# A change to a kernel

A Trainium2 kernel in Tile. Each change is traced through the code before it is run; then its result is given, and at the end why.

## The inputs

From the reference program:

~~~python
D_MODEL = 1024
BATCH = 1
SEQ = 1024
DEPTH = 1
DEC_BATCH = 8
DEC_SEQ = 4
PAST_LEN = 8192
PAGE_SIZE = 128
D_LRU = D_MODEL // 2
LRU_BLOCKS = 8
LRU_BW = D_LRU // LRU_BLOCKS
CONV_W = 4
LRU_C = 8.0
D_RWKV = D_MODEL - D_LRU
RWKV_HEAD = 64
RWKV_HEADS = D_RWKV // RWKV_HEAD
R_DECAY = 64
R_ICLR = 64
R_GATE = 128
D_MIX = D_LRU + D_RWKV
RWKV_PROJ_W = 3 * D_RWKV + R_DECAY + R_ICLR + R_GATE
IN_W = 2 * D_LRU + RWKV_PROJ_W
D_FF = 256 * ((8 * D_MODEL // 3 + 255) // 256)
N_MOD = 9
NORM_EPS = 1e-6
GN_EPS = 64e-5
L2_EPS = 1e-12
kernel_name = "hybrid_rglru_rwkv7_adaln_step"
~~~

The reference program's inputs, by name, type and shape:

~~~text
x_prompt: float32 [1, 1024, 1024]
x_sample: float32 [8, 4, 1024]
c_prompt: float32 [1, 1024]
c_sample: float32 [8, 1024]
state_lru_conv: float32 [1, 8, 3, 512]
state_lru_h: float32 [1, 8, 512]
state_rwkv_shift: float32 [1, 8, 1792]
state_rwkv_wkv: float32 [1, 8, 8, 64, 64]
w_ada: float32 [1, 1024, 9216]
b_ada: float32 [1, 9216]
ffn1_norm: float32 [1, 1024]
ffn1_w_gate: float32 [1, 1024, 2816]
ffn1_w_up: float32 [1, 1024, 2816]
ffn1_w_down: float32 [1, 2816, 1024]
mix_norm: float32 [1, 1024]
w_in: float32 [1, 1024, 2816]
w_out: float32 [1, 1024, 1024]
lru_conv_w: float32 [1, 4, 512]
lru_conv_b: float32 [1, 512]
lru_wx: float32 [1, 8, 64, 64]
lru_bx: float32 [1, 512]
lru_wa: float32 [1, 8, 64, 64]
lru_ba: float32 [1, 512]
lru_lambda: float32 [1, 512]
rwkv_mu: float32 [1, 1792]
rwkv_w0: float32 [1, 512]
rwkv_w2: float32 [1, 64, 512]
rwkv_a0: float32 [1, 512]
rwkv_a2: float32 [1, 64, 512]
rwkv_g2: float32 [1, 128, 512]
rwkv_k_k: float32 [1, 512]
rwkv_k_a: float32 [1, 512]
rwkv_r_k: float32 [1, 8, 64]
rwkv_ln_w: float32 [1, 512]
rwkv_ln_b: float32 [1, 512]
ffn2_norm: float32 [1, 1024]
ffn2_w_gate: float32 [1, 1024, 2816]
ffn2_w_up: float32 [1, 1024, 2816]
ffn2_w_down: float32 [1, 2816, 1024]
final_norm: float32 [1024]
~~~

## The kernel

This version passes the check below. Parts that the changes do not touch are left out, as marked.

~~~python
import numpy as np
from contextlib import ExitStack
import concourse.bass as bass
import concourse.tile as tile
from concourse import mybir
F32 = mybir.dt.float32
F32R = mybir.dt.float32r
AF = mybir.ActivationFunctionType
ALU = mybir.AluOpType
PSUM = bass.MemoryType.PSUM
D, NP, NB, TS = 1024, 1024, 8, 4
T = NP + NB * TS
KD = D // 128
DFF = 2816
NH = DFF // 128
C0 = 352
# ... lines 17 to 23 stand in the diff
L2_EPS = 1e-12
V_N1, V_NM, V_N2, V_NF = 72, 80, 88, 96
V_CW, V_CB, V_BX, V_BA, V_LAM = 104, 120, 124, 128, 132
V_MU, V_W0, V_A0, V_KK, V_KA, V_RK, V_LNW, V_LNB = 136, 150, 154, 158, 162, 166, 170, 174
def trunk(tc, a):
    nc = tc.nc
    es = ExitStack()
    const = es.enter_context(tc.tile_pool(name="const", bufs=1, reuse_waits="tile"))
    W_, PL_, m = {}, {}, {}
    def split(raw, hi, lo):
        nc.scalar.activation(hi, raw, AF.Copy)
        nc.vector.tensor_tensor(lo, raw, hi.bitcast(F32), op=ALU.subtract)
    def weight(src):
        r = W_["r"].tile([128, 1024], F32, tag="wr", name="wr")
        nc.sync.dma_start(r, src)
        h = W_["s"].tile([128, 1024], F32R, tag="wh", name="wh")
        l = W_["s"].tile([128, 1024], F32R, tag="wl", name="wl")
        split(r, h, l)
        return h, l
    def mm3(ps, parts):
        n = len(parts)
        for i, (wh, wl, xh, xl) in enumerate(parts):
            nc.tensor.matmul(ps, wh, xl, start=(i == 0), stop=False)
            nc.tensor.matmul(ps, wl, xh, start=False, stop=False)
            nc.tensor.matmul(ps, wh, xh, start=False, stop=(i == n - 1))
    vec = const.tile([128, 178], F32, name="vec")
    nc.sync.dma_start(vec, a["vec"])
    cT = const.tile([128, KD, 32], F32, name="cT")
    nc.vector.memset(cT, 0.0)
    ctr = const.tile([128, KD, 9], F32, name="ctr")
# ... lines 54 to 62 left out
    hp = es.enter_context(tc.tile_pool(name="hp", bufs=1, reuse_waits="tile"))
    mod = const.tile([128, 72, 9], F32, name="mod")
    E = const.tile([128, 9], F32, name="E")
    nc.vector.tensor_tensor(E, ident[:, 0:9], ident[:, 32:41], op=ALU.add)
    nc.vector.tensor_tensor(E, E, ident[:, 64:73], op=ALU.add)
    nc.vector.tensor_tensor(E, E, ident[:, 96:105], op=ALU.add)
    def ada(b, pp, sp):
        t0, st = (b, KD) if b < KD else (2 * b, 1)
        ps = pp.tile([128, 256], F32, tag="sm", name="adaps")
# ... lines 72 to 79 left out
        r = sp.tile([128, 256], F32, tag="adar", name="adar")
        nc.scalar.activation(r, ps, AF.Copy)
        pt = pp.tile([128, 2, 9], F32, tag="sm", name="adat")
# ... lines 83 to 90 left out
    def rstd_of(ci, pp, sp):
        c, n = CH[ci]
        acc = sp.tile([128, n], F32, tag="t", name="nacc")
        for k in range(KD):
            if k == 0:
                nc.scalar.activation(acc, x[:, 0, c:c + n], AF.Square)
            else:
                sq = sp.tile([128, n], F32, tag="t", name="nsq")
                nc.scalar.activation(sq, x[:, k, c:c + n], AF.Square)
                nc.vector.tensor_tensor(acc, acc, sq, op=ALU.add)
        ps = pp.tile([128, n], F32, tag="sm", name="nps")
        nc.tensor.matmul(ps, ones, acc, start=True, stop=True)
        sd = sp.tile([128, n], F32, tag="t", name="nsd")
        nc.scalar.activation(sd, ps, AF.Sqrt, bias=eps)
        rs = sp.tile([128, n], F32, tag="rs", name="nrs")
        nc.vector.reciprocal(rs, sd)
        return rs
    def norm(k, ci, rs, sc, i_sh, hh, hl, sp):
        c, n = CH[ci]
        np_ = n if ci < 2 else PL
        t = sp.tile([128, n], F32, tag="t", name="nt")
        sh = mod[:, 8 * i_sh + k, :]
        nc.vector.scalar_tensor_tensor(t[:, 0:np_], x[:, k, c:c + np_], sc[:, k, 0:1], rs[:, 0:np_],
                                       op0=ALU.mult, op1=ALU.mult)
        nc.scalar.activation(hh[:, k, c:c + np_], t[:, 0:np_], AF.Identity, bias=sh[:, 0:1])
        nc.vector.scalar_tensor_tensor(hl[:, k, c:c + np_], t[:, 0:np_], sh[:, 0:1],
                                       hh[:, k, c:c + np_].bitcast(F32), op0=ALU.add, op1=ALU.subtract)
        if np_ < n:
            ts = t[:, np_:n]
            tk = ts.rearrange("p (b s) -> p b s", b=NB)
            nc.vector.tensor_tensor(ts, x[:, k, NP:T], rs[:, np_:n], op=ALU.mult)
            nc.vector.tensor_tensor(tk, tk, sc[:, k, 1:9].unsqueeze(2).to_broadcast([128, NB, TS]), op=ALU.mult)
            nc.vector.tensor_tensor(tk, tk, sh[:, 1:9].unsqueeze(2).to_broadcast([128, NB, TS]), op=ALU.add)
            nc.scalar.activation(hh[:, k, NP:T], ts, AF.Copy)
            nc.vector.tensor_tensor(hl[:, k, NP:T], ts, hh[:, k, NP:T].bitcast(F32), op=ALU.subtract)
    def acc_x(ps, ci, ob, g, gs):
        c, n = CH[ci]
        np_ = n if ci < 2 else PL
        nc.vector.scalar_tensor_tensor(x[:, ob, c:c + np_], ps[:, 0:np_], g[:, ob, 0:1], x[:, ob, c:c + np_],
                                       op0=ALU.mult, op1=ALU.add)
        if np_ < n:
            sv = sacc[:, ob, :].rearrange("p (b s) -> p b s", b=NB)
            nc.vector.tensor_tensor(sacc[:, ob, :], ps[:, np_:n], sacc[:, ob, :], op=ALU.add)
    sacc = const.tile([128, KD, 32], F32, name="sacc")
    def add_samples(g):
        for ob in range(KD):
            sv = sacc[:, ob, :].rearrange("p (b s) -> p b s", b=NB)
            nc.vector.tensor_tensor(sv, sv, g[:, ob, 1:9].unsqueeze(2).to_broadcast([128, NB, TS]), op=ALU.mult)
# ... lines 139 to 146 stand in the diff
                next(bg, None)
                wu = weight(a[pre + "_w_up"][m])
                next(bg, None)
                fh = hid.tile([128, T], F32R, tag="fh", name="fh")
                fl = hid.tile([128, T], F32R, tag="fl", name="fl")
                hid_t.append((fh, fl))
                for ci, (c, n) in enumerate(CH):
                    pg = pp.tile([128, n], F32, tag="mm", name="pg")
                    pu = pp.tile([128, n], F32, tag="mm", name="pu")
                    for ps, w in ((pg, wg), (pu, wu)):
                        mm3(ps, [(w[0][:, 128 * k:128 * k + 128], w[1][:, 128 * k:128 * k + 128],
                                  hh[:, k, c:c + n], hl[:, k, c:c + n]) for k in range(KD)])
                    sg = sp.tile([128, n], F32, tag="t", name="sg")
                    nc.scalar.activation(sg, pg, AF.Silu)
                    hf = sp.tile([128, n], F32, tag="t", name="hf")
                    nc.vector.tensor_tensor(hf, pu, sg, op=ALU.mult)
                    split(hf, fh[:, c:c + n], fl[:, c:c + n])
            wd = []
            for m in ms:
                wd.append(weight(a[pre + "_w_down"][m]))
                next(bg, None)
            last = ms[-1] == NH - 1
            jobs = [(ob, ci) for ci in range(3) for ob in range(KD)]
            for ob, ci in jobs:
                c, n = CH[ci]
                ps = pp.tile([128, n], F32, tag="mm", name="pd")
                mm3(ps, [(wd[j][0][:, 128 * ob:128 * ob + 128], wd[j][1][:, 128 * ob:128 * ob + 128],
# ... lines 174 to 180 stand in the diff
    dAR = dram.tile([4, 128, 2, T], F32, name="dar")
    dBV = dram.tile([4, 128, T], F32, name="dbv")
    dT = dram.tile([4, 2, NP, 32], F32, name="dt")
    dTs = [[dram.tile([32 * 32 + 64], F32, name=f"dts{h}{p}") for p in range(2)] for h in range(4)]
    def smp(ap, w=TS):
        return ap.rearrange("p (b s) -> p b s", s=w)
    def chk(ap, w=32):
        return ap.rearrange("p (c s) -> p c s", s=w)
    def mixer_consts():
        m = {}
        w2 = PL_['mc'].tile([128, 512], F32, name="w2a2")
        nc.sync.dma_start(w2, a["w2a2"])
        m["w2"] = w2
        g2 = PL_['mc'].tile([128, 512], F32, name="g2w")
        nc.sync.dma_start(g2, a["g2"])
        m["g2"] = g2
        for n, sh in (("cmask", [128, 64]), ("smask", [32, 64]), ("bmask", [128, NB]), ("shiftT", [128, 14, NB]),
                      ("convT", [128, 4, NB, 3]), ("h0T", [128, 4, NB])):
            m[n] = PL_['mc'].tile(sh, F32, name=n)
            nc.sync.dma_start(m[n], a[n])
        rst = PL_['mc'].tile([128, T], mybir.dt.bfloat16, name="rst")
        nc.vector.memset(rst, 1.0)
        nc.vector.memset(rst[:, 0:NP:32], 0.0)
        nc.vector.memset(rst[:, NP:T:TS], 0.0)
        m["rst"] = rst
        bo = PL_['mc'].tile([128, 128], F32, name="bo")
# ... lines 207 to 210 left out
        hv = PL_['mc'].tile([128, 178], F32, name="hv")
        nc.vector.tensor_scalar(hv, vec, 0.5, None, op0=ALU.mult)
        m["hv"] = hv
        om = PL_['mc'].tile([128, 14], F32, name="om")
        nc.vector.tensor_scalar(om, vec[:, V_MU:V_MU + 14], -1.0, 1.0, op0=ALU.mult, op1=ALU.add)
        m["om"] = om
        oka = PL_['mc'].tile([128, 4], F32, name="oka")
        nc.vector.tensor_scalar(oka, hv[:, V_KA:V_KA + 4], -1.0, 1.0, op0=ALU.mult, op1=ALU.add)
        m["oka"] = oka
        m["shO"] = PL_['mc'].tile([128, 14, 9], F32, name="shO")
        m["cvO"] = PL_['mc'].tile([128, 4, 9, 3], F32, name="cvO")
        m["hO"] = PL_['mc'].tile([128, 4, 9], F32, name="hO")
        m["pc"] = PL_['mc'].tile([128, NC, 4], F32, name="pc")
        m["pcs"] = PL_['mc'].tile([128, 4, NB], F32, name="pcs")
        e2 = PL_['mc'].tile([128, 1], F32, name="gneps")
# ... lines 226 to 228 left out
        t = [PL_['mc'].tile([128, 4], F32, name=f"spt{i}") for i in range(5)]
# ... lines 230 to 248 left out
            w = PL_['mc'].tile([128, 4, 128], F32, name=n)
# ... lines 250 to 257 left out
        for ci, (c, n) in enumerate(CH):
            ps = P.tile([128, n], F32, tag="mm", name="pj")
# ... lines 260 to 276 left out
        for ci, c, n, ps in proj(wi):
# ... lines 278 to 285 left out
    def rwkv_prep(hp_, wa):
# ... lines 287 to 289 left out
        for ci, (c, n) in enumerate(CH):
# ... lines 291 to 306 left out
        nc.vector.tensor_copy(m["pcs"][:, hp_, :].unsqueeze(2), Ps[:, :, 4:5])
# ... lines 308 to 310 left out
        rn = PL_['sm_'].tile([128, 9, 2], F32, tag="rn", name="rn")
# ... lines 312 to 331 left out
        AR = ARt()
# ... lines 333 to 345 left out
        for s0 in (0, 4, 8):
            ns, nch = (4, 4) if s0 < 8 else (1, 1)
            n = 32 * nch
            for par in range(2):
                pg = P.tile([128, 8, 64], F32, tag="q", name="pgm")
                for s in range(ns):
                    for kb, src in ((0, kt), (1, bt)):
                        for c in range(nch):
                            t0 = 128 * (s0 + s) + 32 * c
# ... lines 355 to 357 left out
                gm = PL_['sm_'].tile([128, 8, 64], F32, tag="gm", name="gm")
# ... lines 359 to 366 left out
        rk = PL_['sm_'].tile([128, 128], F32, tag="rk", name="rk")
        nc.vector.tensor_scalar(rk, m["bo"], col(vec, V_RK), None, op0=ALU.mult)
        v_ = shifted(8 + hp_, 16 + hp_)
        bv = S("bv")
        for ci, (c, n) in enumerate(CH):
# ... lines 372 to 375 left out
        for s in range(9):
            n = 128 if s < 8 else 32
            pt = P.tile([128, 3, 128], F32, tag="q", name="ptr")
            for j, src in enumerate((kt, bt, v_)):
                nc.tensor.transpose(pt[0:n, j, :], src[:, 128 * s:128 * s + n], ident)
            kb = PL_['sm_'].tile([128, 2, 3, 64], F32, tag="kbv", name="kbv")
            nc.scalar.activation(kb[0:n].rearrange("p a j v -> p j a v"), pt[0:n].rearrange("p j (a v) -> p j a v", a=2), AF.Copy)
            nc.sync.dma_start(dKBV[hp_, 128 * s:128 * s + n], kb[0:n].rearrange("p a j v -> p a (j v)"))
    def inverse(b):
        M = S("Mt", 1024).rearrange("p (s t) -> p s t", t=32)
        Tt = S("Tt", 1024)
        tmp = S("tm", 1024)
        T3 = Tt.rearrange("p (s t) -> p s t", t=32)
        for h2 in range(2):
            for par in range(2):
                q = 32 * (2 * h2 + par)
                nc.sync.dma_start(M[q:q + 32], dG[2 * b + h2, par].rearrange("(c s) f -> c s f", s=32)[:, :, 64:96])
        nc.vector.memset(Tt, 0.0)
        nc.vector.memset(Tt[:, 0:1024:33], 1.0)
        for t in range(1, 32):
            tv = tmp[:, 0:t * t].rearrange("p (i j) -> p i j", j=t)
            nc.vector.tensor_tensor(tv, T3[:, 0:t, 0:t], M[:, 0:t, t].unsqueeze(1).to_broadcast([128, t, t]), op=ALU.mult)
            nc.vector.tensor_reduce(T3[:, 0:t, t:t + 1], tv, axis=mybir.AxisListType.X, op=ALU.add)
        for h2 in range(2):
            for par in range(2):
                q = 32 * (2 * h2 + par)
                nc.sync.dma_start(dT[2 * b + h2, par].rearrange("(c s) t -> c s t", s=32), T3[q:q + 32])
    def diag4(flat, off, pitch):
        w = 4 * pitch + 4
        return flat[off:off + NB * w].rearrange("(b x) -> b x", x=w)[:, 0:4 * pitch].rearrange("b (s y) -> b s y", y=pitch)[:, :, 0:4]
    def inverse_s():
        z = PL_['sm_'].tile([32, 32], F32, tag="zs", name="zs")
        nc.vector.memset(z, 0.0)
        M = PL_['sm_'].tile([64, 4, 4], F32, tag="Ms", name="Ms")
        Tt = PL_['sm_'].tile([64, 4, 4], F32, tag="Tts", name="Tts")
        tmp = PL_['sm_'].tile([64, 4, 4], F32, tag="tms", name="tms")
        for h in range(4):
            for par in range(2):
                q = 16 * h + 8 * par
                nc.sync.dma_start(dTs[h][par][0:1024].rearrange("(s f) -> s f", f=32), z)
                nc.sync.dma_start(M[q:q + 8], diag4(dGs[h][par], 64, 128))
        nc.vector.memset(Tt, 0.0)
        nc.vector.memset(Tt.rearrange("p s t -> p (s t)")[:, 0:16:5], 1.0)
        for t in range(1, 4):
            tv = tmp[:, 0:t, 0:t]
            nc.vector.tensor_tensor(tv, Tt[:, 0:t, 0:t], M[:, 0:t, t].unsqueeze(1).to_broadcast([64, t, t]), op=ALU.mult)
            nc.vector.tensor_reduce(Tt[:, 0:t, t:t + 1], tv, axis=mybir.AxisListType.X, op=ALU.add)
        for h in range(4):
            for par in range(2):
                q = 16 * h + 8 * par
                nc.sync.dma_start(diag4(dTs[h][par], 0, 32), Tt[q:q + 8])
    QS = [(q, q // 2, q % 2, slice(32 * q, 32 * q + 32)) for q in range(4)]
    def vterm(ps, gm, kb, stop):
        for g2 in range(2):
            for q, par, g1, qs in QS:
                nc.tensor.matmul(ps[qs, g2, :], gm[qs, g2, 0:32], kb[qs, g2, 128:192], start=(g2 == 0), stop=stop and g2 == 1,
                                 tile_position=(32 * q, 32 * q))
    def sterm(ps, ar, j, St, t0, stop):
        for g2 in range(2):
            for q, par, g1, qs in QS:
                v = slice(64 * par, 64 * par + 64)
                nc.tensor.matmul(ps[qs, g2, :], ar[v, 2 * g2 + g1, j, t0:t0 + 32], St[v, 2 * g2 + g1, :],
                                 start=False, stop=stop and g2 == 1, tile_position=(64 * par, 32 * q))
    def uterm(ps, tt, W):
        for g2 in range(2):
            for q, par, g1, qs in QS:
                nc.tensor.matmul(ps[qs, g2, :], tt[qs, g2, :], W[qs, g2, :], start=True, stop=True, tile_position=(32 * q, 32 * q))
    def yterm(ps, gm, kb, U, j, start, stop):
        for g2 in range(2):
            for q, par, g1, qs in QS:
# ... lines 446 to 452 stand in the diff
            kbt = PL_['rg'].tile([128, 4, 2, 192], F32, tag="ckb", name="ckb")
            gmt = PL_['rg'].tile([128, 4, 2, 128], F32, tag="cgm", name="cgm")
            ttt = PL_['rg'].tile([128, 4, 2, 32], F32, tag="ctt", name="ctt")
            for g in range(4):
                nc.sync.dma_start(ar[:, g], dAR[g, :, :, 128 * s:128 * s + 128])
            for q, par, g1, qs in QS:
                for c in range(4):
                    t0 = 128 * s + 32 * c
# ... lines 461 to 487 stand in the diff
                yterm(py[:, c], gm, kb, U, 0, c == 0, False)
                sterm(py[:, c], ar, 1, St, 32 * c, False)
                yterm(py[:, c], gm, kb, U, 1, False, c == 3)
# ... lines 491 to 497 stand in the diff
        nc.vector.tensor_reduce(mu[:, 0:nh].unsqueeze(2), py, axis=mybir.AxisListType.X, op=ALU.add)
        nc.vector.tensor_scalar(mu[:, 0:nh], mu[:, 0:nh], 1.0 / 64, None, op0=ALU.mult)
        yc = PL_['gn_'].tile([128, 8, 64], F32, tag="yc", name="yc")
        nc.vector.tensor_tensor(yc[:, 0:nh], py, mu[:, 0:nh].unsqueeze(2).to_broadcast([128, nh, 64]), op=ALU.subtract)
        sq = PL_['gn_'].tile([128, 8, 64], F32, tag="ysq", name="ysq")
        nc.scalar.activation(sq[:, 0:nh], yc[:, 0:nh], AF.Square)
        va = PL_['sm_'].tile([128, 8], F32, tag="gva", name="gva")
        nc.vector.tensor_reduce(va[:, 0:nh].unsqueeze(2), sq[:, 0:nh], axis=mybir.AxisListType.X, op=ALU.add)
        nc.scalar.activation(va[:, 0:nh], va[:, 0:nh], AF.Sqrt, scale=1.0 / 64, bias=m["gneps"])
        nc.vector.reciprocal(va[:, 0:nh], va[:, 0:nh])
        nc.vector.tensor_tensor(yc[:, 0:nh], yc[:, 0:nh], va[:, 0:nh].unsqueeze(2).to_broadcast([128, nh, 64]), op=ALU.mult)
        pt = P.tile([128, nch, 4, 32], F32, tag="q", name="ptY")
        for c in range(nch):
            nc.tensor.transpose(pt[:, c, :, :].rearrange("p a b -> p (a b)"), yc[:, 2 * c:2 * c + 2, :].rearrange("p a b -> p (a b)"), ident)
        bv = PL_['gn_'].tile([128, 4, 128], F32, tag="bvl", name="bvl")
        for g2 in range(2):
# ... lines 514 to 533 stand in the diff
            for g2 in range(2):
                g = 2 * g2 + g1
                nc.sync.dma_start(kb[qs, g2], dKBV[g, NP:T, par])
                nc.sync.dma_start(gm[qs, g2], dGs[g][par][0:4096].rearrange("(s f) -> s f", f=128))
                nc.sync.dma_start(tt[qs, g2], dTs[g][par][0:1024].rearrange("(s f) -> s f", f=32))
        bm = m["bmask"].unsqueeze(2).to_broadcast([128, NB, 64])
        def from_state(j, ps_small):
            out = PL_['rs_'].tile([128, 2, 64], F32, tag="sW", name="sW")
            nc.vector.tensor_copy(out, ps_small)
            for g2 in range(2):
                ps = P.tile([128, NB, 64], F32, tag="q", name="psS")
# ... lines 545 to 574 stand in the diff
            for l in range(2):
                g = 2 * g2 + l
                ps = P.tile([128, NB, 64], F32, tag="q", name="psN")
                for j in range(2):
                    for q, par, g1, qs in QS:
                        if g1 == l:
# ... lines 581 to 589 stand in the diff
        Rs = smp(R[:, 3 + NP:3 + NP + 56], 7)
        nc.vector.memset(R[:, 0:3], 0.0)
        nc.vector.tensor_copy(Rs[:, :, 0:3], m["convT"][:, f])
        for ci, c, n, ps in proj(f):
            evac_pad(R, 3, ps, ci, c, n)
        nc.vector.tensor_copy(m["cvO"][:, f, 0, :], R[:, NP:NP + 3])
        nc.vector.tensor_copy(m["cvO"][:, f, 1:9, :], Rs[:, :, 4:7])
        xc = S("xc")
        for j in (3, 0, 1, 2):
            w = vec[:, V_CW + 4 * j + f:V_CW + 4 * j + f + 1]
            for out, src in ((xc[:, 0:NP], R[:, j:j + NP]), (smp(xc[:, NP:T]), Rs[:, :, j:j + 4])):
                if j == 3:
                    nc.scalar.activation(out, src, AF.Identity, scale=w, bias=col(V_CB))
                else:
                    nc.vector.scalar_tensor_tensor(out, src, w, out, op0=ALU.mult, op1=ALU.add)
        gx, ga = S("gx"), S("ga")
        for ci, (c, n) in enumerate(CH):
            for w, dst, vb in ((m["wg"][0], gx, V_BX), (m["wg"][1], ga, V_BA)):
                ps = P.tile([128, n], F32, tag="q", name="pgl")
                nc.tensor.matmul(ps, w[:, f, :], xc[:, c:c + n], start=True, stop=True)
                nc.scalar.activation(dst[:, c:c + n], ps, AF.Sigmoid, bias=col(vb))
        th = S("th")
        nc.scalar.activation(th, ga, AF.Tanh, scale=m["sp4"][:, f:f + 1])
        nc.scalar.activation(ga, ga, AF.Exp, scale=m["nsp8"][:, f:f + 1])
        nc.scalar.activation(th, th, AF.Sqrt)
        nc.vector.scalar_tensor_tensor(th, ga, 1.0, th, op0=ALU.add, op1=ALU.mult)
        nc.vector.tensor_tensor(gx, gx, xc, op=ALU.mult)
        nc.vector.tensor_tensor(gx, gx, th, op=ALU.mult)
        a0, b0 = smp(ga[:, NP:T])[:, :, 0:1], smp(gx[:, NP:T])[:, :, 0:1]
        t = PL_['sm_'].tile([128, NB, 1], F32, tag="lt", name="lt")
        nc.vector.tensor_tensor(t, a0, m["h0T"][:, f].unsqueeze(2), op=ALU.mult)
        nc.vector.tensor_tensor(b0, b0, t, op=ALU.add)
        nc.vector.memset(a0, 0.0)
        h = S("h")
        nc.vector.tensor_tensor_scan(h, ga, gx, 0.0, ALU.mult, ALU.add)
        nc.vector.tensor_copy(m["hO"][:, f, 0:1], h[:, NP - 1:NP])
        nc.vector.tensor_copy(m["hO"][:, f, 1:9].unsqueeze(2), smp(h[:, NP:T])[:, :, 3:4])
        ge = S("xc")
        for ci, c, n, ps in proj(4 + f):
            nc.scalar.activation(ge[:, c:c + n], ps, AF.Gelu_apprx_tanh)
        y = S("y")
        nc.vector.tensor_tensor(y, h, ge, op=ALU.mult)
        return y
    def w_out(half):
        for og in range(2):
            W = []
            for kp in range(2):
                r = W_['r'].tile([128, 2, 512], F32, tag="wr", name="wor")
                k0 = 4 * half + 2 * kp
                nc.sync.dma_start(r, a["w_out"][k0:k0 + 2].rearrange("k p o -> p k o")[:, :, 512 * og:512 * og + 512])
                hi = W_['s'].tile([128, 2, 512], F32R, tag="wh", name="woh")
                lo = W_['s'].tile([128, 2, 512], F32R, tag="wl", name="wol")
                split(r, hi, lo)
                W += [(hi[:, j], lo[:, j], k0 + j) for j in range(2)]
            for ci, (c, n) in enumerate(CH):
# ... lines 645 to 651 stand in the diff
        def __init__(self, pool, bufs):
            self.pool, self.bufs = pool, bufs
        def tile(self, shape, dt, tag, name):
            return self.pool.tile(shape, dt, tag=tag, name=name, bufs=self.bufs[tag])
    def opened(ph, name, bufs, **kw):
        return Pool(ph.enter_context(tc.tile_pool(name=name, bufs=1, **kw, reuse_waits="tile")), bufs)
    def h_tiles(n):
        return (hp.tile([128, KD, T], F32R, tag="hh", name="hh" + n), hp.tile([128, KD, T], F32R, tag="hl", name="hl" + n))
    xT = a["xT"].rearrange("(k p) t -> p k t", p=128)
    sc1 = const.tile([128, KD, 9], F32, name="sc1")
    sc2 = const.tile([128, KD, 9], F32, name="sc2")
    sc3 = const.tile([128, KD, 9], F32, name="sc3")
    g1c = const.tile([128, KD, 9], F32, name="g1c")
    g3c = const.tile([128, KD, 9], F32, name="g3c")
# ... lines 666 to 675 stand in the diff
        x = xp.tile([128, KD, T], F32, tag="x", name="x")
        P = opened(ph, "pp", {"mm": 6, "sm": 2}, space=PSUM)
        hid, sp = ffn_pools(ph)
        for (c, n) in CH:
            nc.sync.dma_start(x[:, :, c:c + n], xT[:, :, c:c + n])
        hh, hl = h_tiles("1")
        rs = [rstd_of(ci, P, sp) for ci in range(3)]
        for k in range(KD):
            for _ in ada(k, P, sp):
                pass
            coeff(sc1, 1, k, V_N1)
            for ci in range(3):
                norm(k, ci, rs[ci], sc1, 0, hh, hl, sp)
        def rest():
            for b in range(KD, 36):
                yield from ada(b, P, sp)
                if b == 11:
                    nc.scalar.activation(g1c, mod[:, 16:24, :], AF.Copy, scale=0.5)
        bg = rest()
        ffn("ffn1", hh, hl, g1c, P, sp, hid, bg=bg)
        for _ in bg:
            pass
        for k in range(KD):
            coeff(sc2, 4, k, V_NM)
# ... lines 700 to 717 stand in the diff
                return sl.tile([128, n], F32, "s", name)
            def ARt():
                return sl.tile([128, 2, T], F32, "AR", "AR")
            xw = shifted(12, 20)
            wa = sl.tile([128, T], F32, "wa", "wa")
            nc.scalar.activation(wa[0:64], xw[0:64], AF.Tanh)
# ... lines 724 to 765 stand in the diff
        for ci in range(3):
            r = rstd_of(ci, P, sp)
            for k in range(KD):
                norm(k, ci, r, sc3, 6, hh, hl, sp)
        ffn("ffn2", hh, hl, g3c, P, sp, hid)
        yT = a["yT"].rearrange("(k p) t -> p k t", p=128)
        for ci, (c, n) in enumerate(CH):
            r = rstd_of(ci, P, sp)
            for k in range(KD):
# ... lines 775 to 780 stand in the diff
    L = {}
    xt = np.concatenate([f("x_prompt").reshape(NP, D), f("x_sample").reshape(NB * TS, D)], 0)
    L["xT"] = xt.T
    c = np.concatenate([f("c_prompt"), f("c_sample")], 0)
    L["cT"] = c.T.reshape(KD, 128, 9).transpose(1, 0, 2)
    w = f("w_ada")[0].reshape(2, 4, 128, 72, 128)
    order = [t for j in range(KD) for t in (j, KD + j)] + list(range(2 * KD, 72))
    L["w_ada"] = w[:, :, :, order].reshape(2, 4, 128, 36, 256).transpose(3, 0, 2, 1, 4)
    for p in ("ffn1", "ffn2"):
        for n in ("gate", "up"):
            L[f"{p}_w_{n}"] = f(f"{p}_w_{n}")[0].reshape(KD, 128, NH, 128).transpose(2, 1, 0, 3).reshape(NH, 128, 1024)
        L[f"{p}_w_down"] = f(f"{p}_w_down")[0].reshape(NH, 128, D)
    L["w_in"] = f("w_in")[0].reshape(KD, 128, 22, 128).transpose(2, 1, 0, 3).reshape(22, 128, 1024)
    perm = np.concatenate([64 * (2 * (2 * g2 + j % 2) + j // 2) + np.arange(64) for j in range(4) for g2 in range(2)])
    L["w_out"] = f("w_out")[0][np.concatenate([np.arange(512), 512 + perm])].reshape(KD, 128, D)
# ... lines 796 to 798 left out
    L["vec"] = np.concatenate(vs, 0).T
    L["w2a2"] = np.concatenate([f("rwkv_w2")[0], f("rwkv_a2")[0]], 0)
    L["g2"] = f("rwkv_g2")[0][:, perm]
    L["lru_wx"], L["lru_wa"] = f("lru_wx")[0], f("lru_wa")[0]
    L["shiftT"] = f("state_rwkv_shift")[0].reshape(NB, 14, 128).transpose(2, 1, 0)
    L["convT"] = f("state_lru_conv")[0].reshape(NB, 3, 4, 128).transpose(3, 2, 0, 1)
    L["h0T"] = f("state_lru_h")[0].reshape(NB, 4, 128).transpose(2, 1, 0)
    L["wkvT"] = f("state_rwkv_wkv")[0].reshape(NB, 4, 2, 64, 64).transpose(2, 4, 1, 0, 3).reshape(128, 4, NB, 64)
# ... lines 807 to 809 left out
    L["bmask"] = (p // TS == np.arange(NB)[None, :]).astype(np.float32)
    return {k: np.ascontiguousarray(v) for k, v in L.items()}
_OUTS = {"yT": (D, T), "p_wkv": (128, 4, 64), "s_wkv": (128, 4, NB, 64), "shO": (128, 14, 9), "cvO": (128, 4, 9, 3), "hO": (128, 4, 9)}
def kernel(**inputs):
# ... lines 814 to 828 left out
    pw = g("p_wkv").reshape(2, 64, 4, 64).transpose(2, 0, 3, 1).reshape(1, 1, 8, 64, 64)
# ... lines 830 to 836 left out
~~~

## The check

Each version is built for the chip and then run in the instruction-level simulator with its race detector on. The run must end, and the outputs must be finite and agree with the reference within bounds. A version can fail by a data race, a semaphore race, a deadlock, NaN or inf, wrong values, a read of memory that it has not written, or a refusal by the build. The simulator fills memory that was never written with NaN and refuses most reads of bytes that still belong to an earlier tile. Tile gives a tile its slot at its first write; tiles of one tag take their slots in the order in which the code first writes them, while other ready work may be reordered; a deadlock over slots is found when the kernel is built.

## Change 1, to the kernel above

~~~diff
--- before.py
+++ after.py
@@ -17,7 +17,7 @@
 CH = [(0, 352), (352, 352), (704, 352)]
 PL = NP - 704
 NORM_EPS = 1e-6
-GRP = 3
+GROUPS = [(g, g + 3) for g in range(0, 18, 3)] + [(18, 22)]
 DL = 0.6065306597126334
 NC = NP // 32
 GN_EPS = 64e-5
@@ -139,8 +139,8 @@
         nc.vector.tensor_tensor(x[:, :, NP:T], x[:, :, NP:T], sacc, op=ALU.add)
     def ffn(pre, hh, hl, gc, pp, sp, hid, bg=iter(())):
         nc.vector.memset(sacc, 0.0)
-        for g0 in range(0, NH, GRP):
-            ms = list(range(g0, min(NH, g0 + GRP)))
+        for g0, g1 in GROUPS:
+            ms = list(range(g0, g1))
             hid_t = []
             for m in ms:
                 wg = weight(a[pre + "_w_gate"][m])
@@ -174,7 +174,7 @@
                           hid_t[j][0][:, c:c + n], hid_t[j][1][:, c:c + n]) for j in range(len(ms))])
                 acc_x(ps, ci, ob, gc, None)
         add_samples(gc)
-    dram = es.enter_context(tc.tile_pool(name="dram", bufs=1, space=bass.MemoryType.DRAM, reuse_waits="tile"))
+    dram = es.enter_context(tc.tile_pool(name="dram", bufs=1, space=bass.MemoryType.DRAM))
     dKBV = dram.tile([4, T, 2, 192], F32, name="dkbv")
     dG = dram.tile([4, 2, NP, 128], F32, name="dg")
     dGs = [[dram.tile([32 * 128 + 256], F32, name=f"dgs{h}{p}") for p in range(2)] for h in range(4)]
@@ -446,7 +446,7 @@
                 nc.tensor.matmul(ps[qs, g2, :], gm[qs, g2, 32 + 64 * j:64 + 64 * j], kb[qs, g2, 128:192] if j == 0 else U[qs, g2, :],
                                  start=start and g2 == 0, stop=stop and g2 == 1, tile_position=(32 * q, 32 * q))
     def chain():
-        St = PL_['stp'].tile([128, 4, 64], F32, tag="S", name="S0", bufs=3)
+        St = PL_['stp'].tile([128, 4, 64], F32, tag="S", name="S0")
         nc.vector.memset(St, 0.0)
         for s in range(8):
             ar = PL_['rg'].tile([128, 4, 2, 128], F32, tag="car", name="car")
@@ -461,27 +461,27 @@
                     nc.sync.dma_start(kbt[qs, c], dKBV[g1:4:2, t0:t0 + 32, par].rearrange("g p f -> p g f"))
                     nc.sync.dma_start(gmt[qs, c], dG[g1:4:2, par, t0:t0 + 32].rearrange("g p f -> p g f"))
                     nc.sync.dma_start(ttt[qs, c], dT[g1:4:2, par, t0:t0 + 32].rearrange("g p f -> p g f"))
-            py = P.tile([128, 4, 2, 64], F32, tag="q", name="py")
+            py = P.tile([128, 4, 2, 64], F32, tag="py", name="py")
             for c in range(4):
                 kb, gm, tt = kbt[:, c], gmt[:, c], ttt[:, c]
-                pw = P.tile([128, 2, 64], F32, tag="q", name="pw")
+                pw = P.tile([128, 2, 64], F32, tag="wu", name="pw")
                 vterm(pw, gm, kb, False)
                 sterm(pw, ar, 0, St, 32 * c, True)
                 W = PL_['stp'].tile([128, 2, 64], F32, tag="W", name="W")
                 nc.scalar.activation(W, pw, AF.Copy)
-                pu = P.tile([128, 2, 64], F32, tag="q", name="pu")
+                pu = P.tile([128, 2, 64], F32, tag="wu", name="pu")
                 uterm(pu, tt, W)
                 U = PL_['stp'].tile([128, 2, 64], F32, tag="U", name="U")
                 nc.vector.tensor_copy(U, pu)
                 pd = P.tile([128, 2, 512], F32, tag="pd", name="pd")
                 for j in range(2):
                     for g2 in range(2):
-                        for q, par, g1, qs in QS:
+                        for q, par, g1, qs in QS[0], QS[2], QS[1], QS[3]:
                             v = slice(64 * par, 64 * par + 64)
                             nc.tensor.matmul(pd[v, g1, 64 * g2:64 * g2 + 64], kb[qs, g2, 64 * j:64 * j + 64],
                                              kb[qs, g2, 128:192] if j == 0 else U[qs, g2, :],
                                              start=(j == 0 and g2 == 0), stop=(j == 1 and g2 == 1), tile_position=(32 * q, 64 * par))
-                Sn = PL_['stp'].tile([128, 4, 64], F32, tag="S", name="Sn", bufs=3)
+                Sn = PL_['stp'].tile([128, 4, 64], F32, tag="S", name="Sn")
                 nc.vector.tensor_tensor(Sn.rearrange("p (h l) v -> p l h v", l=2), pd[:, :, 0:128].rearrange("p l (h v) -> p l h v", h=2),
                                         St.rearrange("p (h l) v -> p l h v", l=2), op=ALU.add)
                 nc.vector.tensor_tensor(Sn, Sn, m["pc"][:, 4 * s + c, :].unsqueeze(2).to_broadcast([128, 4, 64]), op=ALU.mult)
@@ -491,7 +491,7 @@
                 St = Sn
             post(py.rearrange("p c a v -> p (c a) v"), 128 * s, 4)
         nc.sync.dma_start(a["p_wkv"], St)
-    def post(py, t0, nch):
+    def post(py, t0, nch, late=None):
         nh = 2 * nch
         w = 32 * nch
         mu = PL_['sm_'].tile([128, 8], F32, tag="gmu", name="gmu")
@@ -514,20 +514,24 @@
             for j in range(4):
                 nc.sync.dma_start(bv[64 * g2:64 * g2 + 64, j, 0:w], dBV[2 * g2 + j % 2, 64 * (j // 2):64 * (j // 2) + 64, t0:t0 + w])
         for g in range(4):
-            o1 = PL_['gn_'].tile([128, 128], F32, tag="o1", name="o1")
+            o1 = PL_['gn_'].tile([128, w], F32, tag="o1" if late is None else f"so{g}", name="o1")
             nc.vector.scalar_tensor_tensor(chk(o1[:, 0:w]), pt[:, :, g, :], vec[:, V_LNW + g:V_LNW + g + 1], chk(bv[:, g, 0:w]),
                                            op0=ALU.mult, op1=ALU.add)
             pg = P.tile([128, w], F32, tag="q", name="pgt")
             nc.tensor.matmul(pg, m["g2"][:, 128 * g:128 * g + 128], m["sgd"][:, t0:t0 + w], start=True, stop=True)
             nc.vector.scalar_tensor_tensor(o1[:, 0:w], o1[:, 0:w], vec[:, V_LNB + g:V_LNB + g + 1], pg, op0=ALU.add, op1=ALU.mult)
-            split(o1[:, 0:w], yh[:, 4 + g, t0:t0 + w], yl[:, 4 + g, t0:t0 + w])
-    def sample_rwkv():
+            if late is not None:
+                late.append(o1)
+            else:
+                split(o1[:, 0:w], m["yh"][:, 4 + g, t0:t0 + w], m["yl"][:, 4 + g, t0:t0 + w])
+    def sample_rwkv(late):
         ar = PL_['rs_'].tile([128, 4, 2, 32], F32, tag="sar", name="sar")
         kb = PL_['rs_'].tile([128, 2, 192], F32, tag="skb", name="skb")
         gm = PL_['rs_'].tile([128, 2, 128], F32, tag="sgm", name="sgm")
         tt = PL_['rs_'].tile([128, 2, 32], F32, tag="stt", name="stt")
-        S0 = PL_['rs_'].tile([128, 4, NB, 64], F32, tag="sS", name="sS")
-        nc.sync.dma_start(S0, a["wkvT"])
+        S0 = [S("sS", 1024).rearrange("p (g b v) -> p g b v", g=2, b=NB) for _ in range(2)]
+        for i in range(2):
+            nc.sync.dma_start(S0[i], a["wkvT"][:, 2 * i:2 * i + 2])
         for g in range(4):
             nc.sync.dma_start(ar[:, g], dAR[g, :, :, NP:T])
         for q, par, g1, qs in QS:
@@ -545,30 +549,31 @@
                 for q, par, g1, qs in QS:
                     v = slice(64 * par, 64 * par + 64)
                     nc.tensor.matmul(ps[qs].rearrange("p b v -> p (b v)"), ar[v, 2 * g2 + g1, j, :],
-                                     S0[v, 2 * g2 + g1].rearrange("p b v -> p (b v)"),
+                                     S0[g2][v, g1].rearrange("p b v -> p (b v)"),
                                      start=True, stop=True, tile_position=(64 * par, 32 * q))
-                t = PL_['rs_'].tile([128, NB, 64], F32, tag="sx", name="sx")
+                t = S("sx", 512).rearrange("p (b v) -> p b v", b=NB)
                 nc.vector.tensor_tensor(t, ps, bm, op=ALU.mult)
                 t2 = PL_['rs_'].tile([128, 64], F32, tag="sx2", name="sx2")
                 nc.vector.tensor_reduce(t2.unsqueeze(2), t.rearrange("p b v -> p v b"), axis=mybir.AxisListType.X, op=ALU.add)
                 nc.vector.tensor_tensor(out[:, g2], out[:, g2], t2, op=ALU.add)
             return out
-        pw = P.tile([128, 2, 64], F32, tag="q", name="pws")
+        pw = P.tile([128, 2, 64], F32, tag="wu", name="pws")
         vterm(pw, gm, kb, True)
         W = from_state(0, pw)
-        pu = P.tile([128, 2, 64], F32, tag="q", name="pus")
+        pu = P.tile([128, 2, 64], F32, tag="wu", name="pus")
         uterm(pu, tt, W)
         U = PL_['rs_'].tile([128, 2, 64], F32, tag="sU", name="sU")
         nc.vector.tensor_copy(U, pu)
-        py = P.tile([128, 2, 64], F32, tag="q", name="pys")
+        py = P.tile([128, 2, 64], F32, tag="wu", name="pys")
         yterm(py, gm, kb, U, 0, True, False)
         yterm(py, gm, kb, U, 1, False, True)
         Y = from_state(1, py)
-        post(Y, NP, 1)
+        post(Y, NP, 1, late)
         for g2 in range(2):
             ex = []
+            es_ = S("se", 1024).rearrange("p (j b v) -> p j b v", j=2, b=NB)
             for j in range(2):
-                e = PL_['rs_'].tile([128, NB, 64], F32, tag=f"se{j}", name="se")
+                e = es_[:, j]
                 src = kb[:, g2, 128:192] if j == 0 else U[:, g2]
                 nc.vector.tensor_tensor(e, src.unsqueeze(1).to_broadcast([128, NB, 64]), bm, op=ALU.mult)
                 ex.append(e)
@@ -581,9 +586,9 @@
                             nc.tensor.matmul(ps[64 * par:64 * par + 64].rearrange("p b v -> p (b v)"), kb[qs, g2, 64 * j:64 * j + 64],
                                              ex[j][qs].rearrange("p b v -> p (b v)"), start=(j == 0), stop=(j == 1),
                                              tile_position=(32 * q, 64 * par))
-                nc.vector.tensor_tensor(S0[:, g], ps, S0[:, g], op=ALU.add)
-                nc.vector.tensor_tensor(S0[:, g], S0[:, g], m["pcs"][:, g, :].unsqueeze(2).to_broadcast([128, NB, 64]), op=ALU.mult)
-        nc.sync.dma_start(a["s_wkv"], S0)
+                nc.vector.tensor_tensor(S0[g2][:, l], ps, S0[g2][:, l], op=ALU.add)
+                nc.vector.tensor_tensor(S0[g2][:, l], S0[g2][:, l], m["pcs"][:, g, :].unsqueeze(2).to_broadcast([128, NB, 64]), op=ALU.mult)
+            nc.sync.dma_start(a["s_wkv"][:, 2 * g2:2 * g2 + 2], S0[g2])
     def lru(f):
         col = lambda i: vec[:, i + f:i + f + 1]
         R = S("R", 3 + NP + 56)
@@ -645,7 +650,7 @@
                 for o4 in range(4):
                     ob = 4 * og + o4
                     ps = P.tile([128, n], F32, tag="mm", name="po")
-                    mm3(ps, [(h_[:, 128 * o4:128 * o4 + 128], l_[:, 128 * o4:128 * o4 + 128], yh[:, k, c:c + n], yl[:, k, c:c + n])
+                    mm3(ps, [(h_[:, 128 * o4:128 * o4 + 128], l_[:, 128 * o4:128 * o4 + 128], m["yh"][:, k, c:c + n], m["yl"][:, k, c:c + n])
                              for h_, l_, k in W])
                     acc_x(ps, ci, ob, g2c, None)
     class Pool:
@@ -666,10 +671,10 @@
     g2c = mod[:, 40:48, :]
     dX = dram.tile([128, KD, T], F32, name="dx")
     def ffn_pools(ph):
-        W_["r"] = ph.enter_context(tc.tile_pool(name="wraw", bufs=4, reuse_waits="tile"))
-        W_["s"] = ph.enter_context(tc.tile_pool(name="wspl", bufs=5, reuse_waits="tile"))
-        hid = ph.enter_context(tc.tile_pool(name="hid", bufs=4, reuse_waits="tile"))
-        sp = opened(ph, "sp", {"t": 4, "rs": 3, "adar": 1})
+        W_["r"] = ph.enter_context(tc.tile_pool(name="wraw", bufs=4, side="right", reuse_waits="tile"))
+        W_["s"] = ph.enter_context(tc.tile_pool(name="wspl", bufs=5, side="right", reuse_waits="tile"))
+        hid = ph.enter_context(tc.tile_pool(name="hid", bufs=4, side="right", reuse_waits="tile"))
+        sp = opened(ph, "sp", {"t": 4, "rs": 3, "adar": 1}, side="right")
         return hid, sp
     with ExitStack() as ph:
         xp = ph.enter_context(tc.tile_pool(name="xp", bufs=1, reuse_waits="tile"))
@@ -700,18 +705,20 @@
             coeff(sc3, 7, k, V_N2)
         nc.scalar.activation(g3c, mod[:, 64:72, :], AF.Copy, scale=0.5)
         hh, hl = h_tiles("2")
-        for ci in range(3):
+        for ci, (c, n) in enumerate(CH):
             r = rstd_of(ci, P, sp)
             for k in range(KD):
                 norm(k, ci, r, sc2, 3, hh, hl, sp)
-        nc.sync.dma_start(dX, x)
+            nc.sync.dma_start(dX[:, :, c:c + n], x[:, :, c:c + n])
+    late = []
+    xst = ExitStack()
     with ExitStack() as mx:
-        PL_["mc"] = mx.enter_context(tc.tile_pool(name="mc", bufs=1, reuse_waits="tile"))
-        P = opened(mx, "ppm", {"mm": 2, "q": 4, "pd": 1}, space=PSUM)
-        m.update(mixer_consts())
-        W_["r"] = mx.enter_context(tc.tile_pool(name="wrawm", bufs=3, reuse_waits="tile"))
-        W_["s"] = mx.enter_context(tc.tile_pool(name="wsplm", bufs=3, reuse_waits="tile"))
+        PL_["mc"] = mx.enter_context(tc.tile_pool(name="mc", bufs=1, side="right", reuse_waits="tile"))
+        W_["r"] = mx.enter_context(tc.tile_pool(name="wrawm", bufs=2, side="right", reuse_waits="tile"))
+        W_["s"] = mx.enter_context(tc.tile_pool(name="wsplm", bufs=3, side="right", reuse_waits="tile"))
         with ExitStack() as ph:
+            P = opened(ph, "ppm", {"mm": 3, "q": 5}, space=PSUM)
+            m.update(mixer_consts())
             sl = opened(ph, "sl", {"s": 13, "AR": 1, "wa": 1})
             PL_["sm_"] = ph.enter_context(tc.tile_pool(name="sm", bufs=2, reuse_waits="tile"))
             def S(name, n=T):
@@ -724,42 +731,42 @@
             nc.scalar.activation(wa[64:128], xw[64:128], AF.Copy)
             for h in range(4):
                 rwkv_prep(h, wa)
-                if h % 2:
-                    inverse(h // 2)
-            inverse_s()
             xg = shifted(13, 21)
             sgd = PL_["mc"].tile([128, T], F32, tag="sgd", name="sgd")
             nc.scalar.activation(sgd, xg, AF.Tanh, scale=0.5)
             nc.vector.tensor_scalar(sgd, sgd, 0.5, 0.5, op0=ALU.mult, op1=ALU.add)
             m["sgd"] = sgd
-            ys = [lru(f) for f in range(4)]
-            yh, yl = h_tiles("y")
-            for f in range(4):
-                split(ys[f], yh[:, f], yl[:, f])
-        with ExitStack() as ph:
-            xp = ph.enter_context(tc.tile_pool(name="xp2", bufs=1, reuse_waits="tile"))
-            x = xp.tile([128, KD, T], F32, tag="x", name="x2")
+            inverse_s()
+            for b in range(2):
+                inverse(b)
+        with ExitStack() as p2:
+            P = opened(p2, "ppc", {"mm": 2, "wu": 2, "pd": 1, "py": 1, "q": 1}, space=PSUM)
+            PL_["sm_"] = p2.enter_context(tc.tile_pool(name="sm2", bufs=2, side="right", reuse_waits="tile"))
+            PL_["stp"] = opened(p2, "stp", {"S": 3, "W": 2, "U": 2}, side="right")
+            PL_["gn_"] = opened(p2, "gn", {"yc": 1, "ysq": 1, "bvl": 1, "o1": 2, "so0": 1, "so1": 1, "so2": 1, "so3": 1}, side="right")
+            PL_["rs_"] = p2.enter_context(tc.tile_pool(name="rsm", bufs=1, side="right", reuse_waits="tile"))
+            PL_["rg"] = p2.enter_context(tc.tile_pool(name="rg", bufs=2, side="right", reuse_waits="tile"))
+            with ExitStack() as ph:
+                sl = opened(ph, "sl2", {"s": 8})
+                ys = [lru(f) for f in range(4)]
+                m["yh"], m["yl"] = h_tiles("y")
+                for f in range(4):
+                    split(ys[f], m["yh"][:, f], m["yl"][:, f])
+                sample_rwkv(late)
+                with tc.high_priority(3000):
+                    chain()
+            x = xst.enter_context(tc.tile_pool(name="xp2", bufs=1, reuse_waits="tile")).tile([128, KD, T], F32, tag="x", name="x2")
             nc.sync.dma_start(x, dX)
             nc.vector.memset(sacc, 0.0)
-            with ExitStack() as p2:
-                PL_["sm_"] = p2.enter_context(tc.tile_pool(name="sm2", bufs=2, reuse_waits="tile"))
-                PL_["stp"] = p2.enter_context(tc.tile_pool(name="stp", bufs=2, reuse_waits="tile"))
-                PL_["gn_"] = opened(p2, "gn", {"yc": 2, "ysq": 1, "bvl": 1, "o1": 2})
-                with tc.tile_pool(name="rg", bufs=2, reuse_waits="tile") as PL_["rg"]:
-                    chain()
-                with tc.tile_pool(name="rsm", bufs=1, reuse_waits="tile") as PL_["rs_"]:
-                    sample_rwkv()
-                w_out(0)
-                w_out(1)
-                add_samples(g2c)
+            for g in range(4):
+                split(late[g], m["yh"][:, 4 + g, NP:T], m["yl"][:, 4 + g, NP:T])
+            w_out(0)
+            w_out(1)
+            add_samples(g2c)
             nc.sync.dma_start(a["shO"], m["shO"])
             nc.sync.dma_start(a["cvO"], m["cvO"])
             nc.sync.dma_start(a["hO"], m["hO"])
-            nc.sync.dma_start(dX, x)
     with ExitStack() as ph:
-        xp = ph.enter_context(tc.tile_pool(name="xp3", bufs=1, reuse_waits="tile"))
-        x = xp.tile([128, KD, T], F32, tag="x", name="x3")
-        nc.sync.dma_start(x, dX)
         P = opened(ph, "pp3", {"mm": 6, "sm": 2}, space=PSUM)
         hid, sp = ffn_pools(ph)
         hh, hl = h_tiles("3")
@@ -775,6 +782,7 @@
                 t = sp.tile([128, n], F32, tag="t", name="yo")
                 nc.vector.scalar_tensor_tensor(t, x[:, k, c:c + n], vec[:, V_NF + k:V_NF + k + 1], r, op0=ALU.mult, op1=ALU.mult)
                 nc.sync.dma_start(yT[:, k, c:c + n], t)
+    xst.close()
     es.close()
 def layout(i):
     f = lambda n: np.asarray(i[n])
~~~

### Trace

**Step 1. The hunks.**
- `GROUPS`: FFN groups of 3 over blocks 0–17, then one group of 4 (18–21); tags `wr`, `wh`, `wl`, `fh`, `fl`.
- `dram` pool loses `reuse_waits`.
- `chain`: tag `S` gets its depth from the wrapper; PSUM tags become `py`, `wu`, `pd`; the `pd` loop order becomes q = 0, 2, 1, 3.
- `post`: new `late` list, tags `so0..so3`; `m["yh"]`, `m["yl"]`.
- `sample_rwkv`: `S0` (two tiles), `sx`, `se` move to tag `s`; small PSUM tiles to `wu`; `s_wkv` is stored in halves.
- `w_out` reads `m["yh"]`.
- FFN pools go to `side="right"`; `dX` is stored per chunk.
- Mixer: PSUM `ppm` {mm 3, q 5}, then `ppc` {mm 2, wu 2, pd 1, py 1, q 1}; `wrawm` depth 2; inverses move after `sgd`; `lru` runs in `sl2` {s 8}; `sample_rwkv` precedes `chain`; `x` lives in `xst` through FFN 2.

**Step 2. The group of four.** Can it hold its tiles? Blocks 18–21 keep 4 `fh` and 4 `fl`, and `hid` has `bufs=4`. `wd` keeps 4 `wh` and 4 `wl` of 5 slots, after the gate and up weights have been consumed. One slot of each stays free. `last` is unused. Fits.

**Step 3. PSUM banks.** `ppm`: 3 + 5 = 8. `ppc`: mm 2, wu 2, `pd` [128,2,512] fp32 = 4 KiB = 2 banks, py [128,4,2,64] = 2 KiB = 1, q 1; total 8. `ppm` closes with `ph` before `ppc` opens, so the count holds.

**Step 4. Slots of `wu` and `py`.** In `chain`, `pw` is read by the copy to `W`, `pu` by the copy to `U`; two slots rotate. `py` is released by the `yc` subtract in `post`. In `sample_rwkv`, `from_state` copies `ps_small` out at once, so `pws`, `pus`, `pys` rotate through two slots without a cycle.

**Step 5. The single slot of `q` in `ppc`.** Which tiles of tag `q` must be alive together?
- `lru`: `pgl` is written by one matmul and read by one Sigmoid; sequential.
- `from_state`: `psS` is read by `tensor_tensor(t, ps, bm)`, whose inputs need no other `q` tile.
- `post`: `pt = P.tile([128, nch, 4, 32], F32, tag="q", name="ptY")` is written by the transposes and takes the one slot. The loop `for g in range(4)` then runs:
 - g = 0: `scalar_tensor_tensor(chk(o1...), pt[:, :, g, :], ...)` reads `pt`. `pg = P.tile([128, w], F32, tag="q", name="pgt")` needs the slot, which is free only after every reader of `pt`, including g = 1, 2, 3. The second `scalar_tensor_tensor` on `o1` reads `pg`.
 - So `pg` of g = 0 waits for the `pt` reads of g = 1..3. That is possible only if those reads can run before it, since ready work may be reordered.

**Step 6. The sample call, `post(Y, NP, 1, late)`.** The tags are `so0..so3`, one slot each. All four reads of `pt` have their own output slot and need only `pt`, `vec` and `bv`. They can run first, `pt` is released, and the four `pg` tiles follow one at a time. No cycle in this call.

**Step 7. The chain call, `post(py..., 128 * s, 4)` with `late=None`.** The tag is `"o1"` and `gn` has `"o1": 2`. At s = 0:
- g = 0 takes `o1` slot A, g = 1 takes slot B; both read `pt`.
- g = 2's first instruction writes a third `o1` tile and needs slot A or B.
- Slot A is released after `split(o1[:, 0:w], m["yh"]..., m["yl"]...)`, which follows the instruction reading `pg` of g = 0.
- `pg` of g = 0 needs the `q` slot, held by `pt` until g = 2 and g = 3 have read it.
- Slot B likewise waits for `pg` of g = 1, written after `pg` of g = 0.

The cycle is: `pt` release → read of g = 2 → `o1` slot → `split` of g = 0 → `pg` of g = 0 → `pt` release. No reordering breaks it. Before the change `q` had 4 slots (`py` already released at that point), so `pt` and `pg` coexisted. A deadlock over slots is found at the build.

**Step 8. Tag `s` with 8 slots.** In `lru`, `xc`, `gx`, `ga`, `th` are alive together, with `R` dead after `xc`. At f = 3 three `y` tiles are held: 3 + 4 = 7, and the scan adds `h` with `ga`, `gx` alive: at most 8. `h_tiles("y")` reuses the `hh` slot after the last `proj`, and the four `ys` are then freed by `split`. `sample_rwkv` holds 2 `S0` plus one `sx` or `se`. The depth suffices.

**Step 9. SBUF space, in bytes per partition, during `sl2`.** `hp` 2 × 33,792 = 67,584; `sl2` 8 × 4,352 (R is 1083 floats, padded) = 34,816; `wrawm` 8,192; `wsplm` 24,576; `rg` 2 × (4,096 + 6,144 + 4,096 + 1,024) = 30,720; `stp` 5,120; `gn` 6,144 + 1,024 + 512 = 7,680; `rsm` about 5,600. Sum about 184,300. `mc` adds about 14 KiB and `const` about 8 KiB, with parts of both in lines left out: near 207,000 against about 212,992 usable. The total is close and cannot be formed exactly. `xp2` (33,792) opens after `sl2` closes and is smaller than it. `side=` and `tc.high_priority` are builder features on which the Trainium skill does not say anything.

**Step 10. The `pd` order.** q = 0 and q = 2 both have `g1 = 0`, so they write the same bank from row tiles 0 and 64, now adjacent on TensorE. Their outputs are partitions 0–63 and 64–127, different quadrants. The Trainium skill page "PSUM — Partial Sum Buffer" measures the collision for row tiles in one bank × quadrant, and quotes a stricter per-bank rule. A possible race report, met only at run time.

**Step 11. Moved reads.** `late[g]` is written in `post` and read inside `p2`, where `gn` is open. `dX` is written in three chunks covering 0–1055 before the load. `dTs` and `dT` are written by the inverses before `sample_rwkv` and `chain`. `S0[g2][v, g1]` belongs to head pair 2·g2 + g1, matching the load `wkvT[:, 2i:2i+2]`. `m["sgd"]` lives in `mc`. `xst.close()` comes after `p2` and `mx` have closed; those SBUF pools are on the other side.

**Step 12. Weighing.** The cycle of step 7 holds on every schedule and appears at the build, before any simulation, so it ranks above the possible bank conflict of step 10. A refusal for space or pool order (steps 9, 11) could come earlier but is not shown by the printed lines. The forecast is a deadlock over the `q` and `o1` slots in the first `post` of `chain`.

Verdict before the run: it deadlocks (chance of passing: 4 in 100).

### Result

The version deadlocked.

~~~text
DeadlockException: Deadlock detected!
Tile bvl_12245 (needed by I-12246, InstDMACopy from kernel.py::515) is waiting for a slot of tag 'bvl' (without tag= or offset=, a tile's tag is its name) of pool 'gn' (bufs=1); all of that tag's slots are held by bvl_11838.
Tile pgt_11849 (needed by I-11850, InstMatmult from kernel.py::521) is waiting for a slot of tag 'q' of pool 'ppc' (bufs=1); all of that tag's slots are held by ptY_11833.
Tile o1_11861 (needed by I-11862, InstTensorScalarPtr from kernel.py::518) is waiting for a slot of tag 'o1' (without tag= or offset=, a tile's tag is its name) of pool 'gn' (bufs=2); all of that tag's slots are held by o1_11847, o1_11854.
Tile py_12745 (needed by I-12796, InstMatmult from kernel.py::446) is waiting for a slot of tag 'py' (without tag= or offset=, a tile's tag is its name) of pool 'ppc' (bufs=1); all of that tag's slots are held by py_12338.
Tile yc_12638 (needed by I-12639, InstTensorTensor from kernel.py::501) is waiting for a slot of tag 'yc' (without tag= or offset=, a tile's tag is its name) of pool 'gn' (bufs=1); all of that tag's slots are held by yc_12231.
Tile pd_12998 (needed by I-12999, InstMatmult from kernel.py::481) is waiting for a slot of tag 'pd' (without tag= or offset=, a tile's tag is its name) of pool 'ppc' (bufs=1); all of that tag's slots are held by pd_12924.
Tile U_12922 (needed by I-12923, InstTensorCopy from kernel.py::475) is waiting for a slot of tag 'U' (without tag= or offset=, a tile's tag is its name) of pool 'stp' (bufs=2); all of that tag's slots are held by U_12774, U_12848.
Tile car_13503 (needed by I-13507, InstDMACopy from kernel.py::457) is waiting for a slot of tag 'car' (without tag= or offset=, a tile's tag is its name) of pool 'rg' (bufs=2); all of that tag's slots are held by car_12689, car_13096.
[cut]
~~~

## Trying a fix

Step 7 found this fault. In the message, `ptY_11833` holds the only `q` slot of `ppc`, `pgt_11849` waits for it, and `o1_11861` waits behind `o1_11847` and `o1_11854`. Moving `pgt` to tag `mm` breaks the cycle in both `post` calls without more SBUF or another bank.

~~~diff
--- before.py
+++ after.py
@@ -518,5 +518,5 @@
             nc.vector.scalar_tensor_tensor(chk(o1[:, 0:w]), pt[:, :, g, :], vec[:, V_LNW + g:V_LNW + g + 1], chk(bv[:, g, 0:w]),
                                            op0=ALU.mult, op1=ALU.add)
-            pg = P.tile([128, w], F32, tag="q", name="pgt")
+            pg = P.tile([128, w], F32, tag="mm", name="pgt")
             nc.tensor.matmul(pg, m["g2"][:, 128 * g:128 * g + 128], m["sgd"][:, t0:t0 + w], start=True, stop=True)
             nc.vector.scalar_tensor_tensor(o1[:, 0:w], o1[:, 0:w], vec[:, V_LNB + g:V_LNB + g + 1], pg, op0=ALU.add, op1=ALU.mult)
~~~

With `pgt` in `mm`, the gate of g = 0 can finish while `ptY` stays live, so `split` frees an `o1` slot for g = 2. The two `mm` slots serve `proj` before `post` and `w_out` after it, and neither holds one across `post`. PSUM stays at 8 banks and SBUF is unchanged. The remaining risk is a fault that the deadlock hid: the new order of the `pd` matmuls in the race detector. Chance of passing: 77 in 100.

The patched version passed the check.

The run confirms that a separate slot for `pgt` ends the deadlock, and the simulator accepted the order of the `pd` matmuls; the patched version was not run on a chip. The patch cures the fault. "breaks the cycle in both `post` calls" is false: by step 6 the sample call had none. It gives up freedom to start `w_out`: its `mm` tiles now queue behind every `pgt`. Four `o1` slots should serve too, if the 1,024 more bytes per partition fit; this is untested.

## Why change 1 failed

The rule is one of counting, from the code and confirmed by the message: a slot returns only after the tile's last reader, so a tile and another that must be written before those readers can finish need separate slots. The same loop stood in the passing kernel, protected by `"q": 4`, which let `pt` and `pg` coexist.

On a chip. The build stops while the instructions are being ordered, so no program exists and nothing reaches a chip.

The trace in hindsight. The forecast was right. Step 7 decided it: its cycle is the one reported. Step 1 lists `pd` among the tags that change, but `pd` already had that tag. Step 9 holds two false figures and a total built on them, none of which touched the forecast. The tiles of `rsm` are all printed and sum to 1,024 + 1,536 + 1,024 + 256 + 512 + 256 + 512 = 5,120 bytes, not about 5,600. The printed tiles of `mc` come to about 15,000 bytes before the `[128, 4, 128]` gate weights of 2,048 bytes each, so likely near 19,000 with the two that `lru` reads, not about 14 KiB. With those figures and the step's 8 KiB for `const`, the total is near 211,000 bytes, not near 207,000. The step also leaves out the pool `sm2`. Parts of `mc` and `const` stand in left-out lines; the step's listed terms recount to 184,288, or 183,808 with `rsm` corrected. The message reports no refusal over space, `side=`, `tc.high_priority` or pool order, and the patched version keeps those features. The second suspicion, step 10's `pd` order with q = 0 and 2 adjacent, remains in the patched version and the race detector accepted it; on a chip this is not run, and the Trainium skill's "PSUM — Partial Sum Buffer" quotes a per-bank rule for row tiles.

To carry over. When a change cuts the slots of a pool tag, list every tile of that tag and check whether one is first written while others with readers pending hold every slot. Then check whether those pending readers depend on the waiting tile, either by data or through a slot that is freed only through it.
